# A change to a kernel

A Trainium2 kernel in raw Bass. Each change is traced through the code before it is run; then its result is given, and at the end why.

## The inputs

From the reference program:

~~~python
D_MODEL = 1024
BATCH = 1
SEQ = 256
DEPTH = 1
D_MIX = D_MODEL
ATT_WIDTH = D_MIX // 2
POOL_WIDTH = D_MIX - ATT_WIDTH
HEAD_DIM = 64
N_HEADS = ATT_WIDTH // HEAD_DIM
IDX_HEADS = 4
IDX_DIM = 64
IDX_ROPE_DIM = 32
INDEX_TOPK = 256
POOL_WINDOWS = (2, 4, 8, 16)
N_POOL_GROUPS = len(POOL_WINDOWS)
POOL_CH = POOL_WIDTH // N_POOL_GROUPS
D_FF = 2816
ROPE_THETA = 10000.0
NORM_EPS = 1e-6
Q_BLOCK = 128
IN_SPLITS = (ATT_WIDTH, ATT_WIDTH, ATT_WIDTH, IDX_HEADS * IDX_DIM, IDX_DIM, IDX_HEADS, POOL_WIDTH)
IN_COLS = sum(IN_SPLITS)
CHUNK = 128
A_WIDTH = D_MODEL
A_HEADS = 8
A_HEAD_DIM = A_WIDTH // A_HEADS
B_WIDTH = D_MODEL
B_GROUPS = 16
B_GROUP_DIM = B_WIDTH // B_GROUPS
CONV_WIDTH = 3
D_FF_2 = ((8 * D_MODEL // 3 + 127) // 128) * 128
N_IN = 2 * A_WIDTH + 3 * B_WIDTH + 2 * D_MODEL
EPS = 1e-6
_drawn_inputs = setup_inputs
def setup_inputs(seed=0):
    out = dict(first_inputs(seed))
    for name, value in second_inputs(seed + 1).items():
        if name != "x":
            out[name + "_2"] = value
    return out
def setup_inputs(seed=0):
    import zlib
    import numpy as np
    out = dict(_drawn_inputs(seed))
    spreads = {}
    factors = {'ffn1_norm': 2.995,
     'q_norm': 8.0,
     'k_norm': 8.0,
     'ffn2_norm': 6.077,
     'sgu_norm_2': 36.528,
     'sgu_b_2': 33.128,
     'ffn2_norm_2': 29.32,
     'pool_scale': 3.932,
     'ffn1_norm_2': 8.0,
     'mix_norm_2': 4.77}
    for name, (base, spread) in spreads.items():
        noise = np.random.default_rng([zlib.crc32(name.encode()), seed]).standard_normal(out[name].shape)
        drawn = base * np.exp(spread * noise) if base else spread * noise
        out[name] = __import__('jax').numpy.asarray(drawn.astype(out[name].dtype))
    for name, factor in factors.items():
        out[name] = (out[name] * factor).astype(out[name].dtype)
    return out
~~~

## The kernel

This version passes the check below. Parts that the changes do not touch are left out, as marked.

~~~python
from contextlib import ExitStack
import numpy as np
import concourse.bass as bass
from concourse import mybir
F32 = mybir.dt.float32
F32R = mybir.dt.float32r
BF16 = mybir.dt.bfloat16
ALU = mybir.AluOpType
ACT = mybir.ActivationFunctionType
AX = mybir.AxisListType
P = 128
D = 1024
S = 256
KC = D // P
TT = S // P
FF = 2816
FC = FF // P
HEADS, HD = 8, 64
ATT = HEADS * HD
# ... lines 20 to 24 left out
EPS = 1e-6
SGU_HEADS = 8
CONV = 3
BW = 1024
# ... lines 29 to 33 left out
TOK_K = BW // 512
# ... lines 35 to 45 left out
COLS = {"ffn1": 0, "mix": 8, "ffn2": 16, "ffn1_2": 24, "mix_2": 32, "ffn2_2": 40, "final": 48, "sgu": 56,
# ... lines 47 to 51 left out
UNSEL, NEG, MASKED = -3.0e38, -2.0e38, -1.0e30
def build(nc, stream, x_in, cols_in, rows_in, const_in, sgu_w_in, pool_w_in, out):
    ctx = ExitStack()
    with ctx:
        def sb(name, shape, dt=F32):
            return ctx.enter_context(nc.sbuf_tensor(name, shape, dt))
        def sem(name):
            return ctx.enter_context(nc.semaphore(name))
# ... lines 60 to 65 left out
        x_sq = sb("x_sq", [P, KC, S])
# ... lines 67 to 71 left out
        r_col = sb("r_col", [P, TT])
        r_col16 = sb("r_col16", [P, TT])
        cols = sb("cols", [P, NCOLS])
        rows = sb("rows", [P, 2 * HD + SGU_HEADS * P])
# ... lines 76 to 79 left out
        zeros = sb("zeros", [P, 512], BF16)
        spare = sb("spare", [P, 1])
        end_tile = sb("end_tile", [P, 4, TT])
# ... lines 83 to 91 stand in the diff
        mix_hi, mix_lo = mix_hl[:, :, 0, :], mix_hl[:, :, 1, :]
        ya_hi, ya_lo = ya_hl[:, :, 0, :], ya_hl[:, :, 1, :]
        yb_hi, yb_lo = yb_hl[:, :, 0, :], yb_hl[:, :, 1, :]
        q_tok = sb("q_tok", [P, 2 * TT, ATT])
        qk_a = sb("qk_a", [P, 2 * TT, ATT])
        qk_b = x_sq[:].rearrange("p (a b) s -> p a (b s)", b=2)
        v_tok = sb("v_tok", [P, TT, D])
        u_tok = v_tok[:, :, ATT:2 * ATT]
        qk_ss = sb("qk_ss", [P, 2 * TT * HEADS])
        qk_ms = sb("qk_ms", [P, 2 * TT * HEADS])
# ... lines 102 to 107 stand in the diff
        idx_w = sb("idx_w", [P, TT, IH])
        idx_t = tmp[:].rearrange("p a s -> p (a s)")[:, 0:4 * TT * (IH + 2) * IROT // 2].rearrange(
# ... lines 110 to 118 stand in the diff
        kT = q_tok[:, 2:4, :].rearrange("p a (b s) -> p (a b) s", b=2)
        logit = qk_a[:, 0:2, :].rearrange("p a (t s) -> p a t s", t=TT)
        prob = qk_a[:, 2:4, :].rearrange("p a (t s) -> p a t s", t=TT)
        neg1 = sb("neg1", [P, HEADS, TT])
        psums = sb("psums", [P, HEADS, TT])
        rsum = sb("rsum", [P, HEADS, TT])
# ... lines 125 to 128 left out
        gb_low, gb_s = hid_b[:, 0, :], y_b[:, 0, :]
        conv_in = sb("conv_in", [P, S + 2])
        sg = x_sq
        u_s = qk_a[:].rearrange("p a (b s) -> p (a b) s", b=2)
        gates, sig, branch, y_sum = (q_tok[:, n, :] for n in range(4))
        merged = tmp[:, 0, :]
        pair = [ctx.enter_context(nc.psum_tensor(f"pair{i}", [P, 2, 512], F32)) for i in range(4)]
        bank = [pair[i // 2][:, i % 2, :] for i in range(8)]
# ... lines 137 to 145 left out
        w_used = sem("w_used")
# ... lines 147 to 154 left out
        tables_made = sem("tables_made")
# ... lines 156 to 166 left out
        r_col_done = sem("r_col_done")
# ... lines 168 to 171 left out
        hid_done = sem("hid_done")
        hid_hi_done = sem("hid_hi_done")
        hid_split = sem("hid_split")
# ... lines 175 to 181 stand in the diff
        qk_normed = sem("qk_normed")
        qk_cos = sem("qk_cos")
        qk_sin = sem("qk_sin")
        qk_roped = sem("qk_roped")
# ... lines 186 to 190 left out
        u_copied = sem("u_copied")
        idx_dots = sem("idx_dots")
        rel_done = sem("rel_done")
        score_sum = sem("score_sum")
# ... lines 195 to 201 stand in the diff
        pool_mean_copied = sem("pool_mean_copied")
        pool_out = sem("pool_out")
        mix_hi_done = sem("mix_hi_done")
# ... lines 205 to 254 left out
        def _(sp):
# ... lines 256 to 272 left out
            for c in range(4):
                sp.wait_ge(out_ready, c + 1)
                sp.dma_start(out[:, 2 * c:2 * c + 2, :], x_sq[:, 2 * c:2 * c + 2, :]).then_inc(stored, 16)
            sp.wait_ge(stored, 64)
        @block.gpsimd
        def _(pool):
# ... lines 279 to 281 left out
            def add_squares(p):
                for k in range(1, KC):
# ... lines 284 to 286 left out
                    nc.gpsimd.tensor_tensor(x_sq[:, 0, :], x_sq[:, 0, :], x_sq[:, k, :], ALU.add).then_inc(x_sq_added, 1)
            def hidden_lo(e):
                for f in range(FC):
                    pool.wait_ge(hid_hi_done, FC * e + f + 1)
                    nc.gpsimd.tensor_tensor(hid_lo[:, f, :], hid_b[:, f % 2, :], hid_hi[:, f, :].bitcast(F32),
# ... lines 292 to 301 left out
            h = HD // 2
            for a in range(2):
                for t in range(TT):
                    gain = rows[:, a * HD:(a + 1) * HD]
                    nc.gpsimd.tensor_tensor(rope_c[:, a, t, :], gain, cos[:, t, :], ALU.mult)
# ... lines 307 to 353 stand in the diff
            hidden_lo(2)
            add_squares(4)
# ... lines 356 to 374 left out
            for m in range(KC):
                pool.wait_ge(mix_hi_done, 4 + HEADS + m + 1)
# ... lines 377 to 380 left out
        def _(act):
            def split(n, i=0, per=0):
                if n >= BLOCKS:
                    return
                slot = n % RING
                act.wait_ge(arrived[slot], 16 * (n // RING + 1) + 16 * (per // RING) * i)
                if n >= RING:
                    act.wait_ge(w_used, n - RING + 1 + per * i)
                nc.scalar.activation(w_hi[:, slot, :], w_raw[:, slot, :], ACT.Copy).then_inc(w_hi_done, 1)
            def square(p, k):
                nc.scalar.activation(x_sq[:, k, :], x[:, k, :], ACT.Square).then_inc(x_sq_done, 1)
            def input_hi(p, k):
                g = COLS[PHASE_GAIN[p]] + k
                nc.scalar.activation(x_hi[:, k, :], x[:, k, :], ACT.Identity, scale=cols[:, g:g + 1]).then_inc(x_hi_done, 1)
            def gained(k):
                g = COLS["final"] + k
                nc.scalar.activation(x[:, k, :], x[:, k, :], ACT.Identity, scale=cols[:, g:g + 1]).then_inc(x_gained, 1)
# ... lines 398 to 423 left out
            def rms_root(p):
                act.wait_ge(ms_done, p + 1)
                nc.scalar.activation(root[:], ms[:], ACT.Sqrt).then_inc(root_done, 1)
            def ffn(e, n0, p):
# ... lines 428 to 430 left out
                def fetch(f, j, i=0):
                    act.wait_ge(w_used, n0 + 2 * f + 2 + 8 * i)
                    nc.scalar.activation(low_s[:], pair[j][:, :, S:2 * S], ACT.Copy).then_inc(low_copied, 1)
# ... lines 434 to 440 left out
                def step(f, i=0):
                    fetch(f - 2, f % 4, i)
                    hidden(f - 3, i)
                    split(n0 + 2 * f + 2, i, 8)
                    gate(4 * i + (f - 2))
                    split(n0 + 2 * f + 3, i, 8)
# ... lines 447 to 475 left out
                if p == 5:
                    act.wait_ge(spare_set, 1)
                    nc.scalar.activation(spare[:], zeros[:, 0:1], ACT.Sqrt).then_inc(spare_set, 1)
# ... lines 479 to 484 left out
            def attention_mixer(n0, p):
                for b in range(3, 6):
                    split(n0 + b)
# ... lines 488 to 503 stand in the diff
                q_w = IH * ID
                for t in range(TT):
                    src, r = bank[t], r_col[:, t:t + 1]
                    nc.scalar.activation(idx_tok[:, t, 0:q_w + ID], src[:, 0:q_w + ID], ACT.Identity, scale=r)
# ... lines 508 to 534 stand in the diff
                    nc.scalar.activation(pool_in[:, g, :], bank[2 + g // 2][:, (g % 2) * S:(g % 2 + 1) * S],
                                         ACT.Copy).then_inc(pool_mean_copied, 1)
                split(n0 + 20)
                for g in range(4):
                    act.wait_ge(pool_out, g // 2 + 1)
                    nc.scalar.activation(mix_hi[:, PAIRS + g, :], bank[2 + g // 2][:, (g % 2) * S:(g % 2 + 1) * S],
                                         ACT.Identity, scale=cols[:, COLS["pool"] + g:COLS["pool"] + g + 1]
# ... lines 542 to 544 left out
                tokens_out([v_tok[:, 0, 0:ATT], v_tok[:, 1, 0:ATT]], [bank[4][:, :], bank[5][:, :]], 19, v_copied)
# ... lines 546 to 551 left out
                for s in range(1, HEADS + 4):
                    if s >= 4:
                        hd = s - 4
                        lo = hd % 2 * HD
# ... lines 556 to 565 left out
                    if s <= HEADS:
# ... lines 567 to 570 left out
                        for t in range(TT):
                            n = (t + 1) * P
                            nc.scalar.activation(prob[:, hd % 2, t, 0:n], logit[:, hd % 2, t, 0:n], ACT.Exp,
                                                 bias=neg1[:, hd, t:t + 1], scale=-1.0,
# ... lines 575 to 577 left out
            def gated_mixer(n0, p):
# ... lines 579 to 583 left out
                act.wait_ge(r_col_done, 2)
                for g in range(2):
                    act.wait_ge(w_used, n0 + 4 * g + 4)
                    for t in range(TT):
                        nc.scalar.activation(v_tok[:, t, g * 512:(g + 1) * 512], bank[4 + 2 * g + t][:, :],
                                             ACT.Gelu_apprx_tanh, scale=r_col[:, t:t + 1]).then_inc(v_gelu, 1)
# ... lines 590 to 592 left out
                for t in range(TT):
                    nc.scalar.activation(qk_a[:, 2 * t:2 * t + 2, :].rearrange("p a c -> p (a c)"), v_tok[:, t, :],
                                         ACT.Square, accum_out=v_ss[:, 0, t:t + 1]).then_inc(v_sq, 1)
                def high_gate_b(m):
                    act.wait_ge(w_used, n0 + 8 + 3 * m + 3)
                    nc.scalar.activation(gb_low, bank[4 * (m % 2) + 2][:, S:2 * S], ACT.Copy).then_inc(gb_copied, 1)
                def first_tap(m):
                    act.wait_ge(conv_read, m + 1)
                    nc.scalar.activation(conv_a, conv_in[:, 0:S], ACT.Identity,
                                         scale=cols[:, COLS["conv"] + m:COLS["conv"] + m + 1]).then_inc(tap_done, 1)
# ... lines 603 to 605 left out
                for m in range(KC):
# ... lines 607 to 612 left out
                    act.wait_ge(w_used, b + 2)
                    nc.scalar.activation(low_s[:], pair[2 * (m % 2)][:, :, S:2 * S], ACT.Copy).then_inc(cx_copied, 1)
# ... lines 615 to 617 left out
                    if m == 0:
                        act.wait_ge(v_ms_done, 1)
                        nc.scalar.activation(v_ss[:, 2, :], v_ss[:, 1, :], ACT.Sqrt).then_inc(v_root_done, 1)
# ... lines 621 to 651 left out
                for m in range(KC):
# ... lines 653 to 655 left out
                    act.wait_ge(w_used, b + 2)
                    nc.scalar.activation(low_s[:], pair[j][:, :, S:2 * S], ACT.Copy).then_inc(gates_copied, 1)
# ... lines 658 to 661 left out
                    act.wait_ge(w_used, b + 4)
                    nc.scalar.activation(hid_b[:], pair[j + 1][:, :, S:2 * S], ACT.Copy).then_inc(y_copied, 1)
# ... lines 664 to 687 left out
            nc.scalar.activation(end_root, end_ms, ACT.Sqrt).then_inc(root_done, 1)
        @block.vector
        def _(dve):
            steps = [0]
            def step(ins):
                steps[0] += 1
                ins.then_inc(dve_step, 1)
                dve.wait_ge(dve_step, steps[0])
            def split(n, i=0, per=0):
                if n >= BLOCKS:
                    return
                slot = n % RING
                dve.wait_ge(w_hi_done, n + 1 + per * i)
                nc.vector.tensor_tensor(w_lo[:, slot, :], w_raw[:, slot, :], w_hi[:, slot, :].bitcast(F32),
                                        ALU.subtract).then_inc(w_split, 1)
# ... lines 703 to 707 left out
            def residual(p):
                for c in range(4):
                    if c < 3:
                        dve.wait_ge(acc_done, 3 * (p // 3) + c + 1)
                    else:
                        dve.wait_ge(w_used, START[p + 1])
                    two = x[:, 2 * c:2 * c + 2, :].rearrange("p a s -> p (a s)")
                    nc.vector.tensor_tensor(two, bank[c][:, :], two, ALU.add).then_inc(x_new, 1)
# ... lines 716 to 721 left out
            def inv_root(ms_ap, root_ap, nt, r):
                step(nc.vector.reciprocal(r, root_ap))
                step(nc.vector.scalar_tensor_tensor(nt, ms_ap, -0.5, r, ALU.mult, ALU.mult))
                step(nc.vector.tensor_tensor(nt, nt, r, ALU.mult))
                return nc.vector.scalar_tensor_tensor(r, nt, 1.5, r, ALU.add, ALU.mult)
            def mean_square(p):
                dve.wait_ge(sumsq_done, p + 1)
                nc.vector.tensor_scalar(ms[:], bank[STAT[p]][:, 0:S], 1.0 / D, EPS, ALU.mult, ALU.add).then_inc(ms_done, 1)
            def inverse_root(p):
                dve.wait_ge(root_done, p + 1)
                inv_root(ms[:], root[:], newton[:], rstd[:]).then_inc(rstd_done, 1)
# ... lines 733 to 736 left out
            def token_scales(n):
# ... lines 738 to 741 left out
                nc.vector.tensor_scalar(r_col16[:], r_col[:], IH ** -0.5 * ID ** -0.5, None,
                                        ALU.mult).then_inc(r_col_done, 1)
            def ffn(e, n0, p):
# ... lines 745 to 749 left out
                def add(f, j, reused=True):
# ... lines 751 to 753 left out
                    nc.vector.tensor_tensor(sum_s, pair[j][:, :, 0:S], low_s[:], ALU.add).then_inc(parts_added, 1)
                    dve.wait_ge(parts_added, FC * e + 1 + f)
                    nc.vector.tensor_tensor(gate_s, gate_s, rstd[:], ALU.mult).then_inc(gate_scaled, 1)
                def product(f, slot, reused=True):
# ... lines 758 to 760 left out
                    nc.vector.tensor_tensor(hid_b[:, slot, :], silu, up_s, ALU.mult).then_inc(hid_done, 1)
                def step(f, i=0):
                    add(4 * i + (f - 2), f % 4)
                    split(n0 + 2 * f + 2, i, 8)
                    product(4 * i + (f - 2), f % 2)
                    split(n0 + 2 * f + 3, i, 8)
# ... lines 767 to 783 left out
                def output(m):
                    if DOWN_ENDS[m]:
                        dve.wait_ge(w_used, n0 + UP_B + DOWN_LAST[m] + 1)
                    else:
                        dve.wait_ge(down_done, (KC - 2) * e + m + 1 - sum(DOWN_ENDS[:m]))
                    y_s = y_b[:, m % 2, :]
                    nc.vector.tensor_reduce(y_s, bank[m % 4].rearrange("p (a s) -> p s a", a=2), AX.X,
                                            ALU.add).then_inc(down_read, 1)
# ... lines 792 to 794 left out
                    nc.vector.tensor_tensor(x[:, m, :], x[:, m, :], y_s, ALU.add).then_inc(x_new, 1)
# ... lines 796 to 804 left out
                    input_lo(p + 1, KC - 1)
            def attention_mixer(n0, p):
# ... lines 807 to 817 stand in the diff
                x1, x2 = heads[:, :, :, 0:h], heads[:, :, :, h:IROT]
                shape = [P, TT, IH + 2, h]
                cos = const[:, C_ICOS:C_ICOS + TT * h].rearrange("p (t d) -> p t d", t=TT).unsqueeze(2).to_broadcast(shape)
                sin = const[:, C_ISIN:C_ISIN + TT * h].rearrange("p (t d) -> p t d", t=TT).unsqueeze(2).to_broadcast(shape)
                t1, t2, t3, t4 = (idx_t[:, n] for n in range(4))
                nc.vector.tensor_tensor(t1, x1, cos, ALU.mult)
                nc.vector.tensor_tensor(t2, x2, sin, ALU.mult)
                nc.vector.tensor_tensor(t3, x2, cos, ALU.mult)
# ... lines 826 to 871 stand in the diff
                    nc.vector.scalar_tensor_tensor(mix_lo[:, PAIRS + g, :],
                                                   bank[2 + g // 2][:, (g % 2) * S:(g % 2 + 1) * S],
                                                   cols[:, COLS["pool"] + g:COLS["pool"] + g + 1],
# ... lines 875 to 890 stand in the diff
                    if s <= HEADS:
                        hd = s - 1
                        dve.wait_ge(logits_done, hd + 1)
# ... lines 894 to 900 stand in the diff
                        lo = hd % 2 * HD
                        dve.wait_ge(mix_hi_done, 4 + hd + 1)
                        nc.vector.tensor_tensor(mix_lo[lo:lo + HD, hd // 2, :], bank[7][lo:lo + HD, 0:S],
                                                mix_hi[lo:lo + HD, hd // 2, :].bitcast(F32),
                                                ALU.subtract).then_inc(mix_split, 1)
                    if 2 <= s <= HEADS + 1:
                        hd = s - 2
                        dve.wait_ge(exp_done, 2 * hd + 2)
                        step(nc.vector.reciprocal(rsum[:, hd, :], psums[:, hd, :]))
# ... lines 910 to 916 left out
            def gated_mixer(n0, p):
# ... lines 918 to 933 left out
                def other_taps(m):
                    dve.wait_ge(tap_done, m + 1)
                    for k in (1, 2):
                        if k == 2:
                            dve.wait_ge(conv_mid, 2 * m + 1)
                        nc.vector.scalar_tensor_tensor(conv_a, conv_in[:, k:S + k], tap(m, k), conv_a, ALU.mult,
                                                       ALU.add).then_inc(conv_mid, 1)
                def add_gate_b(m):
                    dve.wait_ge(gb_copied, m + 1)
                    nc.vector.tensor_tensor(gb_s, bank[4 * (m % 2) + 2][:, 0:S], gb_low, ALU.add).then_inc(gb_added, 1)
# ... lines 944 to 949 left out
                for m in range(KC):
# ... lines 951 to 960 left out
                    if m == 0:
                        dve.wait_ge(v_sq, 2)
                        nc.vector.tensor_scalar(v_ss[:, 1, :], v_ss[:, 0, :], 1.0 / D, EPS, ALU.mult,
                                                ALU.add).then_inc(v_ms_done, 1)
# ... lines 965 to 967 left out
                    nc.vector.tensor_tensor(tmp[:, 0:2, :], pair[2 * (m % 2)][:, :, 0:S], low_s[:], ALU.add).then_inc(cx_added, 1)
# ... lines 969 to 980 left out
                def u_scale(m):
                    dve.wait_ge(w_used, n0 + 32 + m + 1)
# ... lines 983 to 995 left out
                for m in range(KC):
                    nc.vector.scalar_tensor_tensor(
# ... lines 998 to 1000 left out
                        ALU.mult, ALU.add).then_inc(sg_done, 1)
# ... lines 1002 to 1017 left out
                for m in range(KC):
# ... lines 1019 to 1024 left out
                    nc.vector.tensor_tensor(gates.rearrange("p (g s) -> p g s", g=2), pair[j][:, :, 0:S], low_s[:],
                                            ALU.add).then_inc(gates_added, 1)
                    dve.wait_ge(gates_added, m + 1)
                    nc.vector.tensor_tensor(gates.rearrange("p (g s) -> p g s", g=2),
                                            gates.rearrange("p (g s) -> p g s", g=2),
                                            rstd[:].unsqueeze(1).to_broadcast([P, 2, S]), ALU.mult).then_inc(gates_scaled, 1)
# ... lines 1031 to 1033 left out
                    nc.vector.tensor_tensor(y_sum.rearrange("p (g s) -> p g s", g=2), pair[j + 1][:, :, 0:S], hid_b[:],
                                            ALU.add).then_inc(y_added, 1)
# ... lines 1036 to 1039 left out
                    if m:
                        dve.wait_ge(mix_split, 4 + HEADS + m)
                    nc.vector.tensor_tensor(merged, branch[:, 0:S], branch[:, S:2 * S], ALU.add).then_inc(merged_done, 1)
# ... lines 1043 to 1066 left out
            nc.vector.tensor_scalar(end_ms, bank[4][:, 0:TT], 1.0 / D, EPS, ALU.mult, ALU.add).then_inc(ms_done, 1)
# ... lines 1068 to 1079 left out
        def _(pe):
# ... lines 1081 to 1087 left out
            def wide_block(n, dst, b_hl, i=0, per=0):
# ... lines 1089 to 1093 left out
                last.then_inc(w_used, 1)
            def feature_block(n, dst, b_hi, b_lo, i=0, per=0, p=None, ready=None):
# ... lines 1096 to 1104 left out
                last.then_inc(w_used, 1)
            def token_block(n, b, per_block, width, dst, p=None):
                slot = n % RING
                pe.wait_ge(w_split, n + 1)
                for kk in range(min(per_block, KC - b * per_block)):
                    k = b * per_block + kk
                    if p is not None:
                        pe.wait_ge(x_split, 8 * p + k + 1)
                    for t in range(TT):
                        tok, w = slice(t * P, (t + 1) * P), slice(kk * width, (kk + 1) * width)
                        last = three(dst[t][:, 0:width], x_hi[:, k, tok], x_lo[:, k, tok], w_hi[:, slot, w],
                                     w_lo[:, slot, w], k == 0, k == KC - 1)
                last.then_inc(w_used, 1)
            def chunk_block(n, b_hi, b_lo, i=0, per=0, first=False, part=range(KC)):
                slot = n % RING
                pe.wait_ge(w_split, n + 1 + per * i)
                for m in part:
                    w = slice(m * P, (m + 1) * P)
                    last = three(acc(m), w_hi[:, slot, w], w_lo[:, slot, w], b_hi, b_lo, first and m % 2 == 0, False)
                    if m == KC - 1:
                        last.then_inc(w_used, 1)
            def last_chunk(n, b_hi, b_lo):
# ... lines 1127 to 1133 left out
                last.then_inc(w_used, 1)
# ... lines 1135 to 1143 left out
            def ffn(e, n0, p):
                if p == 0:
                    pe.wait_ge(half_split, 2)
                for k in range(KC):
# ... lines 1148 to 1151 left out
                    for c in range(2):
                        slot = (n0 + c) % RING
                        last = both(bank[4 + c][:, :], w_hi[:, slot, w], w_lo[:, slot, w], x_hl[:, k, :, :], k == 0, k == KC - 1)
                        if k == KC - 1:
                            last.then_inc(w_used, 1)
# ... lines 1157 to 1172 left out
                for m in range(KC):
# ... lines 1174 to 1179 left out
                    for k in range(FC):
                        tile = FC * m + k
                        n, w = n0 + UP_B + tile // KC, slice(tile % KC * P, (tile % KC + 1) * P)
# ... lines 1183 to 1188 left out
                        if tile % KC == KC - 1:
                            last.then_inc(w_used, 1)
                        elif k == FC - 1:
                            last.then_inc(down_done, 1)
            def attention_mixer(n0, p):
                for b in range(4):
                    token_block(n0 + b, b, TOK_K, 512, (bank[4], bank[5]), p)
                sum_squares(p)
                for b in range(4):
                    if b == 2:
                        token_scales(p)
                    token_block(n0 + 4 + b, b, TOK_K, 512, (bank[6], bank[7]))
                for b in range(IDX_B):
                    token_block(n0 + 8 + b, b, IDX_K, IDX_W, (bank[0], bank[1]))
                pe.wait_ge(r_col_done, 1)
# ... lines 1204 to 1217 stand in the diff
                        rows_ = slice(hd % 2 * ID, hd % 2 * ID + ID)
                        n = (t + 1) * P
                        dst = bank[6 * t + hd % 2][:, hd // 2 * n:(hd // 2 + 1) * n]
# ... lines 1221 to 1226 stand in the diff
                for g in range(4):
                    for t in range(TT):
                        last = nc.tensor.matmul(bank[2 + g // 2][:, (g % 2) * S + t * P:(g % 2 + 1) * S],
                                                u_tok[:, t, g * P:(g + 1) * P], band[:, t, g, t * P:S], start=(t == 0),
# ... lines 1231 to 1233 left out
                token_block(n0 + 16, 1, TOK_K, 512, (bank[4], bank[5]))
# ... lines 1235 to 1241 left out
                for b in range(2, 4):
                    token_block(n0 + 15 + b, b, TOK_K, 512, (bank[4], bank[5]))
                pe.wait_ge(mix_split, 4)
                pe.wait_ge(rel_done, 4)
                def pooled(g, part=range(KC)):
# ... lines 1247 to 1255 stand in the diff
                            last = nc.tensor.transpose(dst, qk_b[:, 2 * a + t, c * P:(c + 1) * P], ident)
                        if c % 2:
                            last.then_inc(qk_T, 1)
                pooled(1)
                pe.wait_ge(qk_T_copied, 4)
                for s in range(HEADS + 3):
                    if s < HEADS:
                        rows_ = slice(s % 2 * HD, s % 2 * HD + HD)
# ... lines 1264 to 1271 left out
                    if s >= 3:
# ... lines 1273 to 1276 left out
                        pair = slice(hd // 2 * P, (hd // 2 + 1) * P)
# ... lines 1278 to 1300 left out
                pe.wait_ge(mix_split, 4 + HEADS)
                last_chunk(n0 + 26, mix_hi[:, 3, :], mix_lo[:, 3, :])
            def gated_mixer(n0, p):
# ... lines 1304 to 1310 left out
                pe.wait_ge(r_col_done, 2)
# ... lines 1312 to 1345 left out
                base = 4 + HEADS
                pe.wait_ge(y_added, KC - 1)
                for c in range(KC - 1):
                    pe.wait_ge(mix_split, base + c + 1)
                    chunk_block(n0 + 72 + c, mix_hi[:, c, :], mix_lo[:, c, :], first=(c == 0))
                pe.wait_ge(mix_split, base + KC)
# ... lines 1352 to 1396 left out
def _constants():
# ... lines 1398 to 1411 left out
    for g, w in enumerate(POOLS):
        for t in range(S):
            lo = max(0, t - w + 1)
# ... lines 1415 to 1462 left out
~~~

## The check

Each version is built for the chip and then run in the instruction-level simulator with its race detector on. The run must end, and the outputs must be finite and agree with the reference within bounds. A version can fail by a data race, a semaphore race, a deadlock, NaN or inf, wrong values, a read of memory that it has not written, or a refusal by the build. The simulator fills memory that was never written with NaN and refuses most reads of bytes that still belong to an earlier tile. The race detector takes semaphore waits and drains, with what follows from them, as order. Queue order serves between TensorE's matmuls and transposes, except in the row-tile case below; on another engine it does not order a compute instruction's write after an earlier compute instruction's read, whatever the distance. It also counts as data races, when nothing orders them, two engines on one PSUM bank and 32-partition quadrant, reads included; two matmuls from different row tiles of one tiling mode into one bank and quadrant; and two Pool instructions in which different Q7 cores both read or both write the same 16 partitions, the cores being counted from each operand's start partition. A wait on an engine's compute instruction covers its earlier compute instructions. Most reads of SBUF or PSUM bytes last written under another tensor's name are refused, padding included.

## Change 1, to the kernel above

~~~diff
--- before.py
+++ after.py
@@ -83,9 +83,8 @@
         end_ms, end_root, end_nt, end_r = (end_tile[:, n, :] for n in range(4))
         tmp = sb("tmp", [P, 4, S])
         sum_s, gate_s, up_s, silu = tmp[:, 0:2, :], tmp[:, 0, :], tmp[:, 1, :], tmp[:, 2, :]
-        low_s = sb("low_s", [P, 2, S])
-        hid_b = sb("hid_b", [P, 2, S])
-        y_b = sb("y_b", [P, 2, S])
+        side = sb("side", [P, 6, S])
+        low_s, hid_b, y_b = side[:, 0:2, :], side[:, 2:4, :], side[:, 4:6, :]
         wide = sb("wide", [P, 3 * KC, 2, S], F32R)
         hid_hl, mix_hl, ya_hl, yb_hl = wide[:, 0:FC], wide[:, 0:KC], wide[:, KC:2 * KC], wide[:, 2 * KC:3 * KC]
         hid_hi, hid_lo = hid_hl[:, :, 0, :], hid_hl[:, :, 1, :]
@@ -102,6 +101,7 @@
         qk_root = sb("qk_root", [P, 2 * TT * HEADS])
         qk_nt = sb("qk_nt", [P, 2 * TT * HEADS])
         qk_r = sb("qk_r", [P, 2 * TT * HEADS])
+        qk_f = sb("qk_f", [P, 2 * TT * HEADS])
         rope_c = sb("rope_c", [P, 2, TT, HD])
         rope_s = sb("rope_s", [P, 2, TT, HD])
         idx_tok = sb("idx_tok", [P, TT, (IH + 2) * ID])
@@ -110,9 +110,9 @@
             "p (a t h d) -> p a t h d", a=4, t=TT, h=IH + 2)
         qiT = sb("qiT", [P, 2, S])
         kiT = sb("kiT", [P, S])
-        rel = x_sq[:].rearrange("p (t h) s -> p t h s", t=TT)
+        rel = (side[:, 4:6, :].rearrange("p a (b s) -> p (a b) s", b=2), side[:, 0:4, :])
         score = sb("score", [P, TT, S])
-        work = sb("work", [P, TT, S])
+        causal = sb("causal", [P, TT, S])
         top8 = sb("top8", [P, TT, 8])
         bias = sb("bias", [P, TT, S])
         qT = q_tok[:, 0:2, :].rearrange("p a (b s) -> p (a b) s", b=2)
@@ -175,7 +175,7 @@
         down_done = sem("down_done")
         down_read = sem("down_read")
         y_scaled = sem("y_scaled")
-        q_copied = sem("q_copied")
+        qk_factor = sem("qk_factor")
         qk_sq = sem("qk_sq")
         qk_ms_done = sem("qk_ms_done")
         qk_root_done = sem("qk_root_done")
@@ -195,7 +195,7 @@
         score_done = sem("score_done")
         top_found = sem("top_found")
         top_taken = sem("top_taken")
-        score_masked = sem("score_masked")
+        causal_made = sem("causal_made")
         sel_done = sem("sel_done")
         bias_done = sem("bias_done")
         pool_mean = sem("pool_mean")
@@ -307,47 +307,20 @@
                     nc.gpsimd.tensor_tensor(rope_s[:, a, t, 0:h], gain[:, h:HD], sin[:, t, 0:h], ALU.mult)
                     last = nc.gpsimd.tensor_tensor(rope_s[:, a, t, h:HD], gain[:, 0:h], sin[:, t, h:HD], ALU.mult)
                     last.then_inc(tables_made, 1)
+            nc.gpsimd.memset(score[:], 0.0).then_inc(causal_made, 1)
+            pool.wait_ge(causal_made, 1)
+            nc.gpsimd.affine_select(out=causal[:], in_=score[:], compare_op=ALU.is_ge, fill=NEG, base=0,
+                                    pattern=[[P, TT], [-1, S]], channel_multiplier=1).then_inc(causal_made, 1)
             hidden_lo(0)
             add_squares(1)
-            pool.wait_ge(tables_made, 4)
-            def heads_of(tile):
-                return tile.rearrange("p (h d) -> p h d", d=HD)
-            def cosine_terms(a):
-                for t in range(TT):
-                    nc.gpsimd.tensor_tensor(heads_of(qk_a[:, 2 * a + t, :]), heads_of(q_tok[:, 2 * a + t, :]),
-                                            rope_c[:, a, t, :].unsqueeze(1).to_broadcast([P, HEADS, HD]),
-                                            ALU.mult).then_inc(qk_cos, 1)
-            def sine_terms(a):
-                for t in range(TT):
-                    src, dst = heads_of(q_tok[:, 2 * a + t, :]), heads_of(qk_b[:, 2 * a + t, :])
-                    for lo, hi in ((0, h), (h, 0)):
-                        nc.gpsimd.tensor_tensor(dst[:, :, lo:lo + h], src[:, :, hi:hi + h],
-                                                rope_s[:, a, t, lo:lo + h].unsqueeze(1).to_broadcast([P, HEADS, h]),
-                                                ALU.mult).then_inc(qk_sin, 1)
             def terms_together(a):
                 pool.wait_ge(qk_sin, 4 * (a + 1))
                 pool.wait_ge(qk_cos, 2 * (a + 1))
                 for t in range(TT):
                     nc.gpsimd.tensor_tensor(qk_b[:, 2 * a + t, :], qk_b[:, 2 * a + t, :], qk_a[:, 2 * a + t, :],
                                             ALU.add).then_inc(qk_roped, 1)
-            pool.wait_ge(qk_normed, 1)
-            cosine_terms(0)
-            for t in range(TT):
-                n = (t + 1) * P
-                pool.wait_ge(score_done, t + 1)
-                nc.gpsimd.affine_select(out=work[:, t, 0:n], in_=score[:, t, 0:n], compare_op=ALU.is_ge, fill=NEG,
-                                        base=t * P, pattern=[[-1, n]], channel_multiplier=1).then_inc(score_masked, 1)
-            sine_terms(0)
             terms_together(0)
-            pool.wait_ge(qk_normed, 2)
-            cosine_terms(1)
-            sine_terms(1)
             terms_together(1)
-            for t in range(TT):
-                n = (t + 1) * P
-                pool.wait_ge(sel_done, t + 1)
-                nc.gpsimd.affine_select(out=bias[:, t, 0:n], in_=score[:, t, 0:n], compare_op=ALU.is_ge, fill=MASKED,
-                                        base=t * P, pattern=[[-1, n]], channel_multiplier=1).then_inc(bias_done, 1)
             add_squares(2)
             hidden_lo(1)
             add_squares(3)
@@ -488,16 +461,22 @@
                 rms_root(p)
                 for b in range(6, 10):
                     split(n0 + b)
-                act.wait_ge(r_col_done, 1)
                 def tokens_out(dst, src, used, done):
                     act.wait_ge(w_used, n0 + used)
                     for t in range(TT):
                         nc.scalar.activation(dst[t], src[t], ACT.Identity, scale=r_col[:, t:t + 1]).then_inc(done, 1)
-                tokens_out([q_tok[:, 0, :], q_tok[:, 1, :]], [bank[4][:, :], bank[5][:, :]], 4, q_copied)
+                def token_squares(a):
+                    act.wait_ge(qk_cos, 2 * a + 2)
+                    act.wait_ge(qk_sin, 4 * a + 4)
+                    for t in range(TT):
+                        nc.scalar.activation(q_tok[:, 2 * a + t, :], bank[4 + 2 * a + t][:, :], ACT.Square,
+                                             scale=r_col[:, t:t + 1]).then_inc(qk_sq, 1)
                 split(n0 + 10)
+                act.wait_ge(r_col_done, 1)
+                token_squares(0)
                 split(n0 + 11)
-                tokens_out([q_tok[:, 2, :], q_tok[:, 3, :]], [bank[6][:, :], bank[7][:, :]], 8, q_copied)
                 split(n0 + 12)
+                token_squares(1)
                 split(n0 + 13)
                 split(n0 + 14)
                 act.wait_ge(w_used, n0 + 11)
@@ -508,27 +487,23 @@
                     nc.scalar.activation(idx_tok[:, t, q_w + ID:q_w + 2 * ID], src[:, q_w:q_w + ID], ACT.Identity, scale=r)
                     nc.scalar.activation(idx_w[:, t, :], src[:, q_w + ID:IDX_W], ACT.Identity,
                                          scale=r_col16[:, t:t + 1]).then_inc(idx_copied, 1)
-                for a in range(2):
-                    act.wait_ge(q_copied, 2 * a + 2)
-                    nc.scalar.activation(qk_a[:, 2 * a:2 * a + 2, :], q_tok[:, 2 * a:2 * a + 2, :],
-                                         ACT.Square).then_inc(qk_sq, 1)
+                act.wait_ge(qk_ms_done, 1)
+                nc.scalar.activation(qk_root[:], qk_ms[:], ACT.Sqrt).then_inc(qk_root_done, 1)
                 split(n0 + 15)
-                split(n0 + 16)
                 act.wait_ge(idx_T, 1)
                 nc.scalar.activation(qiT[:].rearrange("p c s -> p (c s)"), bank[6][:, :], ACT.Copy).then_inc(idx_T_copied, 1)
                 nc.scalar.activation(kiT[:], bank[7][:, 0:S], ACT.Copy).then_inc(idx_T_copied, 1)
+                split(n0 + 16)
                 split(n0 + 17)
-                act.wait_ge(qk_ms_done, 1)
-                nc.scalar.activation(qk_root[:], qk_ms[:], ACT.Sqrt).then_inc(qk_root_done, 1)
-                split(n0 + 18)
-                tokens_out([u_tok[:, 0, :], u_tok[:, 1, :]], [bank[2][:, :], bank[3][:, :]], 15, u_copied)
                 act.wait_ge(idx_dots, 1)
                 for t in range(TT):
                     n = (t + 1) * P
                     for odd in range(2):
-                        nc.scalar.activation(rel[:, t, odd::2, 0:n],
+                        nc.scalar.activation(rel[t][:, odd::2, :],
                                              bank[6 * t + odd][:, 0:2 * n].rearrange("p (h s) -> p h s", h=2),
                                              ACT.Relu).then_inc(rel_done, 1)
+                tokens_out([u_tok[:, 0, :], u_tok[:, 1, :]], [bank[2][:, :], bank[3][:, :]], 15, u_copied)
+                split(n0 + 18)
                 split(n0 + 19)
                 for g in range(4):
                     act.wait_ge(pool_mean, g // 2 + 1)
@@ -807,11 +782,39 @@
                 for b in range(3, 6):
                     split(n0 + b)
                 rms(p)
-                for b in range(6, 10):
-                    split(n0 + b)
+                split(n0 + 6)
+                split(n0 + 7)
+                def heads_of(tile):
+                    return tile.rearrange("p (h d) -> p h d", d=HD)
+                def rotation_terms(a):
+                    dve.wait_ge(w_used, n0 + 4 * a + 4)
+                    h = HD // 2
+                    for t in range(TT):
+                        src, dst = heads_of(bank[4 + 2 * a + t]), heads_of(qk_b[:, 2 * a + t, :])
+                        nc.vector.tensor_tensor(heads_of(qk_a[:, 2 * a + t, :]), src,
+                                                rope_c[:, a, t, :].unsqueeze(1).to_broadcast([P, HEADS, HD]),
+                                                ALU.mult).then_inc(qk_cos, 1)
+                        for lo, hi in ((0, h), (h, 0)):
+                            nc.vector.tensor_tensor(dst[:, :, lo:lo + h], src[:, :, hi:hi + h],
+                                                    rope_s[:, a, t, lo:lo + h].unsqueeze(1).to_broadcast([P, HEADS, h]),
+                                                    ALU.mult).then_inc(qk_sin, 1)
+                def token_square_sums(a):
+                    dve.wait_ge(qk_sq, 2 * a + 2)
+                    step(nc.vector.tensor_reduce(qk_ss[:, 16 * a:16 * a + 16],
+                                                 q_tok[:, 2 * a:2 * a + 2, :].rearrange("p t (h d) -> p (t h) d", d=HD),
+                                                 AX.X, ALU.add))
+                dve.wait_ge(tables_made, 4)
+                rotation_terms(0)
+                split(n0 + 8)
+                split(n0 + 9)
                 token_scales(1)
-                for b in range(10, 15):
-                    split(n0 + b)
+                split(n0 + 10)
+                rotation_terms(1)
+                split(n0 + 11)
+                split(n0 + 12)
+                token_square_sums(0)
+                token_square_sums(1)
+                nc.vector.tensor_scalar(qk_ms[:], qk_ss[:], 1.0 / HD, EPS, ALU.mult, ALU.add).then_inc(qk_ms_done, 1)
                 dve.wait_ge(idx_copied, 2)
                 heads = idx_tok[:].rearrange("p t (h d) -> p t h d", d=ID)
                 h = IROT // 2
@@ -826,46 +829,51 @@
                 step(nc.vector.tensor_tensor(t4, x1, sin, ALU.mult))
                 nc.vector.tensor_tensor(x1, t1, t2, ALU.subtract).then_inc(idx_roped, 1)
                 nc.vector.tensor_tensor(x2, t3, t4, ALU.add).then_inc(idx_roped, 1)
+                split(n0 + 13)
+                split(n0 + 14)
+                dve.wait_ge(qk_root_done, 1)
+                step(inv_root(qk_ms[:], qk_root[:], qk_nt[:], qk_r[:]))
+                for t in range(TT):
+                    q_f, k_f = slice(t * HEADS, (t + 1) * HEADS), slice((TT + t) * HEADS, (TT + t + 1) * HEADS)
+                    nc.vector.tensor_scalar(qk_f[:, q_f], qk_r[:, q_f], r_col[:, t:t + 1], -HD ** -0.5, ALU.mult,
+                                            ALU.mult).then_inc(qk_factor, 1)
+                    nc.vector.tensor_scalar(qk_f[:, k_f], qk_r[:, k_f], r_col[:, t:t + 1], None, ALU.mult).then_inc(qk_factor, 1)
+                dve.wait_ge(qk_factor, 2 * TT)
+                dve.wait_ge(qk_roped, 4)
+                heads = qk_b[:, 2:4, :].rearrange("p t (h d) -> p (t h) d", d=HD)
+                nc.vector.tensor_tensor(heads, heads, qk_f[:, 16:32].unsqueeze(2).to_broadcast([P, 16, HD]),
+                                        ALU.mult).then_inc(qk_normed, 1)
                 split(n0 + 15)
                 split(n0 + 16)
-                for a in range(2):
-                    dve.wait_ge(qk_sq, a + 1)
-                    step(nc.vector.tensor_reduce(qk_ss[:, 16 * a:16 * a + 16],
-                                                 qk_a[:, 2 * a:2 * a + 2, :].rearrange("p t (h d) -> p (t h) d", d=HD),
-                                                 AX.X, ALU.add))
-                nc.vector.tensor_scalar(qk_ms[:], qk_ss[:], 1.0 / HD, EPS, ALU.mult, ALU.add).then_inc(qk_ms_done, 1)
-                split(n0 + 17)
-                dve.wait_ge(qk_root_done, 1)
-                step(inv_root(qk_ms[:], qk_root[:], qk_nt[:], qk_r[:]))
-                for a in range(2):
-                    heads = q_tok[:, 2 * a:2 * a + 2, :].rearrange("p t (h d) -> p (t h) d", d=HD)
-                    nc.vector.tensor_tensor(heads, heads, qk_r[:, 16 * a:16 * a + 16].unsqueeze(2).to_broadcast([P, 16, HD]),
-                                            ALU.mult).then_inc(qk_normed, 1)
+                dve.wait_ge(causal_made, 2)
                 for hd in range(IH):
                     for t in range(TT):
                         n = (t + 1) * P
                         dst, w = score[:, t, 0:n], idx_w[:, t, hd:hd + 1]
                         if hd == 0:
                             dve.wait_ge(rel_done, 2 * t + 2)
-                            last = nc.vector.tensor_scalar(dst, rel[:, t, hd, 0:n], w, None, ALU.mult)
+                            last = nc.vector.scalar_tensor_tensor(dst, rel[t][:, hd, :], w, causal[:, t, 0:n], ALU.mult, ALU.add)
                         else:
                             dve.wait_ge(score_sum, TT * hd + t - 1)
-                            last = nc.vector.scalar_tensor_tensor(dst, rel[:, t, hd, 0:n], w, dst, ALU.mult, ALU.add)
+                            last = nc.vector.scalar_tensor_tensor(dst, rel[t][:, hd, :], w, dst, ALU.mult, ALU.add)
                         last.then_inc(score_done if hd == IH - 1 else score_sum, 1)
-                split(n0 + 18)
+                split(n0 + 17)
                 def top_round(r):
                     for t in range(TT):
                         if r:
                             dve.wait_ge(top_taken, TT * (r - 1) + t + 1)
                         else:
-                            dve.wait_ge(score_masked, t + 1)
-                        nc.vector.max(top8[:, t, :], work[:, t, 0:(t + 1) * P]).then_inc(top_found, 1)
+                            dve.wait_ge(score_done, t + 1)
+                        nc.vector.max(top8[:, t, :], score[:, t, 0:(t + 1) * P]).then_inc(top_found, 1)
                     for t in range(TT):
                         dve.wait_ge(top_found, TT * r + t + 1)
-                        nc.vector.match_replace(work[:, t, 0:(t + 1) * P], top8[:, t, :], work[:, t, 0:(t + 1) * P],
+                        nc.vector.match_replace(score[:, t, 0:(t + 1) * P], top8[:, t, :], score[:, t, 0:(t + 1) * P],
                                                 UNSEL).then_inc(top_taken, 1)
-                for r in range(4):
-                    top_round(r)
+                top_round(0)
+                top_round(1)
+                split(n0 + 18)
+                top_round(2)
+                top_round(3)
                 split(n0 + 19)
                 for g in range(4):
                     dve.wait_ge(mix_hi_done, 2 * (g // 2) + 2)
@@ -875,16 +883,20 @@
                                                    mix_hi[:, PAIRS + g, :].bitcast(F32), ALU.mult,
                                                    ALU.subtract).then_inc(mix_split, 1)
                 top_round(4)
+                top_round(5)
                 split(n0 + 20)
-                top_round(5)
                 top_round(6)
-                split(n0 + 21)
                 top_round(7)
                 for t in range(TT):
                     dve.wait_ge(top_taken, TOPK // 8 * TT - 1 + t)
-                    nc.vector.tensor_scalar(score[:, t, 0:(t + 1) * P], work[:, t, 0:(t + 1) * P], UNSEL, MASKED,
+                    nc.vector.tensor_scalar(bias[:, t, 0:(t + 1) * P], score[:, t, 0:(t + 1) * P], UNSEL, MASKED,
                                             ALU.not_equal, ALU.mult).then_inc(sel_done, 1)
-                for b in range(22, 24):
+                for t in range(TT):
+                    dve.wait_ge(sel_done, t + 1)
+                    own = slice(t * P, (t + 1) * P)
+                    nc.vector.scalar_tensor_tensor(bias[:, t, own], causal[:, t, own], MASKED, bias[:, t, own], ALU.max,
+                                                   ALU.min).then_inc(bias_done, 1)
+                for b in range(21, 24):
                     split(n0 + b)
                 dve.wait_ge(bias_done, 2)
                 for s in range(1, HEADS + 4):
@@ -894,7 +906,8 @@
                         for t in range(TT):
                             n = (t + 1) * P
                             nc.vector.tensor_tensor_reduce(logit[:, hd % 2, t, 0:n], bank[4 + hd % 2][:, t * P:t * P + n],
-                                                           bias[:, t, 0:n], -HD ** -0.5, -MASKED, ALU.add, ALU.min,
+                                                           bias[:, t, 0:n], qk_f[:, t * HEADS + hd:t * HEADS + hd + 1],
+                                                           -MASKED, ALU.add, ALU.min,
                                                            neg1[:, hd, t:t + 1]).then_inc(logits_read, 1)
                     if s >= 4:
                         hd = s - 4
@@ -1204,14 +1217,14 @@
                 for b in range(2):
                     token_block(n0 + 11 + b, b, TOK_K, 512, (bank[2], bank[3]))
                 pe.wait_ge(idx_roped, 2)
-                pe.wait_ge(q_copied, 4)
+                pe.wait_ge(qk_sq, 4)
+                pe.wait_ge(qk_sin, 8)
                 for c in range(3):
                     for t in range(TT):
                         dst = bank[6 + c // 2][:, (c % 2) * S + t * P:(c % 2) * S + (t + 1) * P]
                         last = nc.tensor.transpose(dst, idx_tok[:, t, c * P:(c + 1) * P], ident)
                 last.then_inc(idx_T, 1)
-                for b in range(2, 4):
-                    token_block(n0 + 11 + b, b, TOK_K, 512, (bank[2], bank[3]))
+                token_block(n0 + 13, 2, TOK_K, 512, (bank[2], bank[3]))
                 pe.wait_ge(idx_T_copied, 2)
                 for t in range(TT):
                     for hd in range(IH):
@@ -1221,6 +1234,7 @@
                         last = nc.tensor.matmul(dst, qiT[rows_, hd // 2, t * P:(t + 1) * P], kiT[rows_, 0:n], start=True,
                                                 stop=True, skip_group_check=True)
                 last.then_inc(idx_dots, 1)
+                token_block(n0 + 14, 3, TOK_K, 512, (bank[2], bank[3]))
                 token_block(n0 + 15, 0, TOK_K, 512, (bank[4], bank[5]))
                 band = const[:, C_BAND:].rearrange("p (t g s) -> p t g s", t=TT, g=4)
                 pe.wait_ge(u_copied, 2)
@@ -1247,9 +1261,11 @@
                     chunk_block(n0 + 19 + g, mix_hi[:, PAIRS + g, :], mix_lo[:, PAIRS + g, :], first=(g == 0), part=part)
                 pooled(0)
                 for a in range(2):
-                    pe.wait_ge(qk_roped, 2 * a + 2)
                     if a:
+                        pe.wait_ge(qk_normed, 1)
                         pe.wait_ge(v_copied, 2)
+                    else:
+                        pe.wait_ge(qk_roped, 2)
                     for c in range(PAIRS):
                         for t in range(TT):
                             dst = bank[(6, 7, 4, 5)[2 * a + c // 2]][:, (c % 2) * S + t * P:(c % 2) * S + (t + 1) * P]
~~~

### Trace

1. Hunks in order.
 - `low_s`, `hid_b`, `y_b` become slices of one `side` [P,6,S].
 - `qk_f` [P,32] is new.
 - `rel` moves from `x_sq` to `side`; `work` becomes `causal`.
 - Semaphores: `q_copied` becomes `qk_factor`, `score_masked` becomes `causal_made`.
 - Pool builds `causal` early, loses the rotation terms and both late selects, and keeps `terms_together`.
 - ACT squares q and k straight from banks 4-7 into `q_tok`, and its splits are reordered.
 - DVE takes the rotation from PSUM, the factors, the k scaling, `score` with causal, in-place top rounds, and `bias`.
 - The logit scale becomes a `qk_f` column.
 - PE waits on `qk_sq` 4 and `qk_sin` 8, moves block n0+14 behind the dots, and waits on `qk_normed` 1.

2. Shapes of `rel`. `rel[0]` is `side[:,4:6,:]` viewed as [P,4,128]; `rel[1]` is [P,4,256]. For t=0, n=128, the ReLU writes `[:, odd::2, :]`, [P,2,128], from `bank[odd][:,0:256]`; for t=1, [P,2,256] from 512 columns. Both agree. All four heads are written (odd 0 and 1) before `rel_done` reaches 2t+2.

3. Does ACT's `rel` write race the old users of `low_s`, `hid_b`, `y_b`? ACT waits `idx_dots`, which PE reaches after `idx_roped` 2 from DVE, so all earlier DVE accesses are covered. Pool's read of `hid_b` is `hidden_lo(0)`. Pool runs `terms_together` after it, but that is not in the `idx_dots` chain. One chain runs through `add_squares(1)`: `x_sq_added`, PE `sum_squares(p)`, and DVE's `sumsq_done` wait in `mean_square(p)`. Pool's `add_squares(1)` stands after `hidden_lo(0)`, so that sequence covers it. PE's own wait sits in left-out lines, but without it the squares feeding the statistic would already be unordered. Later, the DVE reads of `rel` are awaited through `score_sum` and `score_done` before `hid_b` or `y_b` is written again.

4. `qk_b` is `x_sq`, now written by DVE in `rotation_terms(0)`. `rms(p)` precedes it, and `mean_square` waits `sumsq_done`, so PE's statistic read is done. Could PE's `token_scales(p)` also read `x_sq`? Its body is left out. DVE's `token_scales` has only a few lines before `r_col16`, and ACT's printed sequence has just one root before `r_col_done`, consistent with `rstd` being turned into a column. The printed lines show no read of `x_sq`.

5. Rotation counts. For a=0: `w_used` n0+4, then per t one `qk_cos` and two `qk_sin`, giving 2 and 4; for a=1, 4 and 8. ACT `token_squares(a)` waits 2a+2 and 4a+4, so DVE has left the banks before ACT reads them. Meanwhile PE writes 6,7, 0,1 or 2,3. DVE on 6,7 overlaps ACT on 4,5 only: different banks. Each DVE instruction has one PSUM input and an SBUF table, which the Trainium skill's PSUM page permits. `tables_made` 4 covers the tables.

6. PE reuse: the transposes into 6,7 and block n0+15 into 4,5 follow `qk_sq` 4 (ACT's last reads) and `qk_sin` 8 (DVE's last reads, with `qk_cos` before). The dots into 6,7 follow `idx_T_copied` 2. Banks 0,1 were released through `idx_copied` and `idx_roped`. Moving block n0+14 after the dots leaves banks 2,3 untouched by them.

7. Is there a cycle? DVE: splits 6,7, terms 0, splits 8,9, scales, split 10, terms 1, split 11. ACT produces 11 after `token_squares(0)`, which needs terms 0 and `r_col_done`, both done. Split 12 is before `token_squares(1)`. DVE then waits `qk_sq` 4, which needs terms 1, done. `idx_copied` needs `w_used` n0+11, whose last split is 10, plus ACT splits 13 and 14, which wait `w_used` n0+14-RING and n0+15-RING. With a ring of 3 or more that is at most n0+12, satisfied by split 11.

8. Next, DVE waits `qk_root_done`; ACT's Sqrt needs only `qk_ms_done`, already given. DVE waits `qk_roped` 4; Pool needs only the terms. Split 15 comes from ACT before `idx_T`; split 16 after it, and PE's transposes need nothing later from DVE. ACT split 17 at ring 3 waits n0+15, block 14, whose split DVE did before `qk_root_done`. `rel_done` then follows. Splits 21 to 23 come after the top rounds, which need no other engine. No cycle appears; RING itself is not printed.

9. `causal`: Pool zeroes `score` (inc 1), waits, then keeps 0 where 128t + p - s >= 0 and writes NEG elsewhere (inc 2). DVE waits 2 before writing `score`. Head 0 gives rel*w + causal; later heads add to dst, and NEG absorbs terms of ordinary size. UNSEL lies below NEG, so a masked element that no round has chosen is never taken as already selected.

10. Top rounds: r=0 waits `score_done` t+1, r=7 yields `top_taken` 15 for t=0 and 16 for t=1, matching `TOPK // 8 * TT - 1 + t` if TOPK is 64, as eight rounds imply. `bias` becomes 0 where chosen, MASKED otherwise. The own block takes min(max(causal, MASKED), bias): causal 0 leaves bias, NEG gives -1e30. For t=1, columns 0:128 are all past keys, so they need no mask. `sel_done` and `bias_done` order these.

11. Factors: `qk_ss` columns 16a + 8t + h. q columns are 8t+h, k columns 16+8t+h; `qk_f` uses the same. Four increments meet `2 * TT`. Squares carry `r_col`, so `qk_r` is the inverse RMS of the scaled row, and `r_col * qk_r` restores the factor the raw terms lack. The gain sits in the tables. The k rows are scaled in place after `qk_roped` 4; PE transposes them after `qk_normed`. The q factor, with -1/8, falls on the query partition of the logit. Is the sign kept? Yes, negative as before, so min and Exp with scale -1 still work. Masked entries become about 1e30 times the factor: finite and far above any logit.

12. Is a [P,1] operand legal as that scale? The Trainium skill's VectorE page describes a scalar operand as an immediate or a per-partition [P,1] value; for `tensor_tensor_reduce` in particular it does not say. `qk_f` is fp32 in SBUF, and only one pointer scalar is used. This remains a residual doubt about the builder.

13. Reuse of `q_tok` as `qT`/`kT` comes after `qk_T`, behind PE's `mix_split` 4, which follows DVE's sums. `logit` writes to `qk_a` follow DVE's `qk_roped` 4. SBUF grows only by `qk_f`; `causal` replaces `work` exactly.

14. Weighing: no fault was followed to a failure. The riskiest new access is DVE's write of `qk_b` over `x_sq` ahead of `token_scales(1)`, closed for the statistic by `dve.wait_ge(sumsq_done, p + 1)`; next is the pointer scale of the logits. The forecast is a pass.

Verdict before the run: it passes the check (chance of passing: 85 in 100).

### Result

The version passed the check. It also gave the right result on a Trainium2 chip.

## Why change 1 passed

A near version failed with a data race:

~~~text
PsumBankConflict: PSUM bank conflict (core 0): DVE READ(pair3) and the earlier Activation READ(pair3) both use PSUM bank 6, partitions 0-31, and nothing orders them: the earlier instruction is Activation instruction #186 and engine DVE is only synchronized with Activation instructions through #185.
Prior Instruction I-893 : ACT Activation wait:S[w_used]>=74 out=[dt.float32@q_tok_set+1024:[[2048, 128], [1, 512]]] in=[dt.float32@pair3_set:[[1024, 128], [1, 512]], 0, dt.float32@r_col_set:[[2, 128], [1, 1]], 0] func=ActivationFunctionType.Square  update:S[qk_sq]++1
[cut]
~~~

From that version to this one:

~~~diff
--- before.py
+++ after.py
@@ -462,5 +462,4 @@
                 for b in range(6, 10):
                     split(n0 + b)
-                act.wait_ge(r_col_done, 1)
                 def tokens_out(dst, src, used, done):
                     act.wait_ge(w_used, n0 + used)
@@ -468,13 +467,15 @@
                         nc.scalar.activation(dst[t], src[t], ACT.Identity, scale=r_col[:, t:t + 1]).then_inc(done, 1)
                 def token_squares(a):
-                    act.wait_ge(w_used, n0 + 4 * a + 4)
+                    act.wait_ge(qk_cos, 2 * a + 2)
+                    act.wait_ge(qk_sin, 4 * a + 4)
                     for t in range(TT):
                         nc.scalar.activation(q_tok[:, 2 * a + t, :], bank[4 + 2 * a + t][:, :], ACT.Square,
                                              scale=r_col[:, t:t + 1]).then_inc(qk_sq, 1)
+                split(n0 + 10)
+                act.wait_ge(r_col_done, 1)
                 token_squares(0)
-                split(n0 + 10)
-                token_squares(1)
                 split(n0 + 11)
                 split(n0 + 12)
+                token_squares(1)
                 split(n0 + 13)
                 split(n0 + 14)
~~~

The easiest place to break is the two-engine reading of banks 4 to 7. DVE's `rotation_terms(a)` and ACT's `token_squares(a)` both read `bank[4 + 2 * a + t]`. The Trainium skill's PSUM page says two engines may not use one bank and quadrant at once, reads included. The check counts that too.

In the near version `token_squares` waited only `act.wait_ge(w_used, n0 + 4 * a + 4)`, PE's completion, which DVE also waits for. Nothing then ordered the two readers for a=1. The message fits: the Square writes `q_tok` at offset 1024, which is index 2, so a=1, t=0, bank 6. Its wait is `S[w_used]>=74`. The DVE reader is not named; likely it is a `rotation_terms(1)` multiply. DVE had seen ACT only through #185, likely the activation of `split(n0 + 10)`.

The a=0 pair was ordered there already, since `act.wait_ge(r_col_done, 1)` stood earlier and DVE's `token_scales(1)` follows `rotation_terms(0)`.

This version waits `act.wait_ge(qk_cos, 2 * a + 2)` and `act.wait_ge(qk_sin, 4 * a + 4)`: 2 and 4, then 4 and 8. These are exactly DVE's increments, so all its reads have ended. PE waits `qk_sq` 4 and `qk_sin` 8 before it rewrites those banks.

The trace in hindsight. The forecast was right. Step 5 decided it, naming the two counts and that DVE "has left the banks"; step 14 ranked another access as riskier. Steps 4, 7 and 8 rested on left-out lines (`token_scales`, `RING`), and step 10 on `TOPK` being 64. Step 8 did not trace DVE's `mix_hi_done` wait between the top rounds. The result settles for the simulator that the order of splits ends, that `x_sq` may be overwritten there, and that the builder takes the [P,1] scale of step 12. The chip result is reported separately as right.

To carry over. When a second engine starts reading PSUM banks that another engine also reads, check that one of the two waits for the other's own increments, directly or through another engine's wait; when both wait only for the matmul that filled the bank, that orders neither reader against the other.
